# A change to a kernel

A Trainium2 kernel in raw Bass. Each change is traced through the code before it is run; then its result is given, and at the end why.

## The inputs

From the reference program:

~~~python
D_MODEL = 1024
BATCH = 1
SEQ = 512
DEPTH = 2
DEC_BATCH = 8
DEC_SEQ = 8
PAST_LEN = 4096
PAGE_SIZE = 128
N_MIXERS = 2
N_MLSTM = (DEPTH + 1) // 2
N_S5 = DEPTH // 2
M_HEADS = 8
QK_DIM = D_MODEL // 2
V_DIM = D_MODEL
DK = QK_DIM // M_HEADS
DV = V_DIM // M_HEADS
MLSTM_CHUNK = 64
IN_COLS = 2 * QK_DIM + 2 * V_DIM + 2 * M_HEADS
S5_GROUP = 16
S5_GROUPS = D_MODEL // S5_GROUP
S5_STATE = 64
DT_MIN = 0.001
DT_MAX = 0.1
D_FF = 4 * D_MODEL
EPS = 1e-6
kernel_name = "mlstm_s5_hybrid_decode_step"
~~~

The reference program's inputs, by name, type and shape:

~~~text
x_prompt: float32 [1, 512, 1024]
x_sample: float32 [8, 8, 1024]
state_mlstm_C: float32 [1, 8, 8, 64, 128]
state_mlstm_n: float32 [1, 8, 8, 64]
state_mlstm_m: float32 [1, 8, 8]
state_s5_re: float32 [1, 8, 64, 64]
state_s5_im: float32 [1, 8, 64, 64]
norm_mix_g: float32 [2, 1024]
norm_ffn_g: float32 [2, 1024]
norm_final_g: float32 [1024]
mlstm_w_in: float32 [1, 1024, 3088]
mlstm_b_i: float32 [1, 8]
mlstm_b_f: float32 [1, 8]
mlstm_head_norm_g: float32 [1, 1024]
mlstm_w_out: float32 [1, 1024, 1024]
s5_lambda_re: float32 [1, 64, 64]
s5_lambda_im: float32 [1, 64, 64]
s5_log_dt: float32 [1, 64]
s5_b_re: float32 [1, 64, 64, 16]
s5_b_im: float32 [1, 64, 64, 16]
s5_c_re: float32 [1, 64, 16, 64]
s5_c_im: float32 [1, 64, 16, 64]
s5_d: float32 [1, 1024]
s5_w_glu: float32 [1, 1024, 2048]
ffn_w_up: float32 [2, 1024, 4096]
ffn_w_down: float32 [2, 4096, 1024]
~~~

## The kernel

This version passes the check below. Parts that the changes do not touch are left out, as marked.

~~~python
from contextlib import ExitStack
import numpy as np
import concourse.bass as bass
from concourse import mybir
ALU = mybir.AluOpType
ACT = mybir.ActivationFunctionType
F32 = mybir.dt.float32
F32R = mybir.dt.float32r
P = 128
D = 1024
KT = D // P
B = 8
T = 8
TS = B * T
L = 512
N = TS + L
HN = N // 2
COLS = N // T
# ... lines 19 to 27 left out
SP = 64
GP = G // 2
# ... lines 30 to 73 left out
def build(nc, x_prompt, x_sample, st_C, st_n, st_m, st_re, st_im, g_mix, g_ffn, g_fin, w_in, b_i, b_f,
# ... lines 75 to 78 left out
    d_u = nc.dram_tensor("d_u", (T, GC, G, COLS), F32, kind="Internal").ap()
    d_y = nc.dram_tensor("d_y", (D, T, COLS), F32, kind="Internal").ap()
# ... lines 81 to 86 left out
    with ctx:
# ... lines 88 to 125 left out
        with ExitStack() as mixer:
# ... lines 127 to 137 left out
            Kblk = sb("Kblk", [TS, 2, B, DK], stack=mixer)
# ... lines 139 to 143 left out
            MB = sb("MB", [TS, B], stack=mixer)
# ... lines 145 to 152 left out
        with ExitStack() as s5_mem:
            EC = sb("EC", [P, GP, SP], stack=s5_mem)
            ES = sb("ES", [P, GP, SP], stack=s5_mem)
# ... lines 156 to 161 left out
            h0 = sb("h0", [P, 2, B, GP], stack=s5_mem)
# ... lines 163 to 171 left out
            with ExitStack() as buf_mem:
                buf_mem.enter_context(nc.sbuf_tensor("rbuf_tbuf", [P, 2, N], F32))
                hB = sb("hB", [P, 8, HN], stack=buf_mem)
            rowsel = ptmp[:, 0, 0:11 * GC]
            with ExitStack() as s5_run:
# ... lines 177 to 180 left out
                Hst = sb("Hst", [P, 2, 2, 4, COLS + 1], stack=s5_run)
                hP = sb("hP", [P, 2, GP], stack=s5_run)
                R2 = sb("R2", [P, COLS], stack=s5_run)
# ... lines 184 to 195 left out
        with ExitStack() as s5_a:
            U2 = sb("U2", [P, G, COLS], stack=s5_a)
# ... lines 198 to 201 left out
        hN = unat[:, 4, 0:2 * B * GP].rearrange("p (r b g) -> p r b g", r=2, b=B)
# ... lines 203 to 214 left out
        ps = ctx.enter_context(nc.psum_tensor("ps", [P, 8, 512], F32))
        def halves(ap):
            return ap.rearrange("p (n c) -> p n c", n=2)
        def steps(ap):
            return ap.rearrange("p (t b) -> p b t", t=T)
        def blocks(ap):
            return ap.rearrange("p (b t) -> p b t", t=T)
        pair_raw = (raw1[:], raw[:].rearrange("p s k c -> p (s k c)").rearrange("p (k c) -> p k c", c=2 * P))
        raw1_slabs = raw1[:].rearrange("p k c -> p (k c)").rearrange("p (s k c) -> p s k c", s=2, k=KT)
        def up_raw(slab):
            return raw1_slabs[:, behind(slab)] if behind(slab) in (0, 1) else raw[:, slab % 2]
        def quads(p):
            r = pair_raw[p % 2]
            return [r[:, 4 * k:4 * k + 4, m * P:(m + 1) * P] for m in range(2) for k in range(2)]
        def raw1_loads(p, extra=0):
            f, j = divmod(p, PAIRS_F)
            return 16 * (4 * f + j // 2 + 1 + extra)
        def pair_loads(p):
            return 16 * (p // 2 + 1) if p % 2 else raw1_loads(p)
        def two(w):
            return w.rearrange("p (h k) c -> p h k c", h=2)
        def slab_ps(s):
            return ps[:, 2 * s:2 * s + 2, 0:HN]
        def sems(names):
            return [ctx.enter_context(nc.semaphore(n)) for n in names.split()]
        (x_in, vec_in, lam_in, craw_in, nrow_in, gate_in, b_in, st5_in) = sems(
            "x_in vec_in lam_in craw_in nrow_in gate_in b_in st5_in")
        (dve_step, act_step, pool_step) = sems(
            "dve_step act_step pool_step")
        (const_done, xt_done, x_ready, vec_pe, vec_ready, lam_pe, lam_act, lam_dve, craw_pe, craw_ready) = sems(
            "const_done xt_done x_ready vec_pe vec_ready lam_pe lam_act lam_dve craw_pe craw_ready")
        (whi_done, w_ready, slab_done) = sems(
            "whi_done w_ready slab_done")
        (sq_done, sq0_done, sq7_done, acc_done, xhi_done, xg_ready, stat_done, rms_done, R_ready) = sems(
            "sq_done sq0_done sq7_done acc_done xhi_done xg_ready stat_done rms_done R_ready")
        (scaled, squared, hhi_done, hid_ready) = sems(
            "scaled squared hhi_done hid_ready")
        (gate_pe, gate_act, am_ready, q4_clear, q4_ready, m_ready, dec_rhs, tk_pe, ex_ready) = sems(
            "gate_pe gate_act am_ready q4_clear q4_ready m_ready dec_rhs tk_pe ex_ready")
        (att_const, kv_done, kv_act, kv_dve, osig_act, osig_ready, us_done, us_arg, us_exp, es_ready) = sems(
            "att_const kv_done kv_act kv_dve osig_act osig_ready us_done us_arg us_exp es_ready")
        (ub_out, s_done, exp_done, p1_done, p_done, p_masked) = sems(
            "ub_out s_done exp_done p1_done p_done p_masked")
        (qblk_ready, ncol_ready, pv3_done, pv_done, ot3_act, ot_act, ot_ready, ssq_done, ms_ready, rstd_ready, htok_ready,
         ht_done, hf_ready) = sems(
            "qblk_ready ncol_ready pv3_done pv_done ot3_act ot_act ot_ready ssq_done ms_ready rstd_ready htok_ready ht_done "
            "hf_ready")
        (kws_ready, upa_done, upb_done, cb_done, c_new, n_pe, n_rows) = sems(
            "kws_ready upa_done upb_done cb_done c_new n_pe n_rows")
        (bb_done, pool_pre, taps_done, kt_act, taps_set, taps_out, h0_act) = sems(
# ... lines 265 to 272 stand in the diff
            "fin_pe fin_act fin_ready xf_ready yt_done y_act y_dve y_out out_done")
        (pair_sums, hid_sums, x_added) = sems(
            "pair_sums hid_sums x_added")
        blk_in, ub_in, raw_in, ps_free, c_in, c_out, y2_out = (
            [ctx.enter_context(nc.semaphore(f"{n}{s}")) for s in range(2)]
            for n in ("blk_in", "ub_in", "raw_in", "ps_free", "c_in", "c_out", "y2_out"))
        u2_in = [ctx.enter_context(nc.semaphore(f"u2_in{j}")) for j in range(4)]
        mt_in = [ctx.enter_context(nc.semaphore(f"mt_in{j}")) for j in range(4)]
        u_out = yn_in = [ctx.enter_context(nc.semaphore(f"u_out_yn_in{k}")) for k in range(KT)]
        class Steps:
            def __init__(self, eng, own):
                self.eng, self.own, self.n = eng, own, 0
            def link(self, ins):
                self.n += 1
                ins.then_inc(self.own, 1)
                self.eng.wait_ge(self.own, self.n)
        def load_slab(sp, base, j, src):
            s = base % 2
            if base >= 2:
                sp.wait_ge(w_ready, split_no(base) - 2 + 2 * j)
            sp.dma_start(raw[:, s], src).then_inc(raw_in[s], 16)
        def split_hi(act, base, j):
            s = base % 2
            if base >= 2:
                act.wait_ge(slab_done, product_no(base) - 2 + 2 * j)
            act.wait_ge(raw_in[s], 16 * raw_no(base) + 16 * j)
            nc.scalar.activation(whi[:, s], raw[:, s], ACT.Copy).then_inc(whi_done, 1)
        def split_lo(dve, base, j):
            s = base % 2
            dve.wait_ge(whi_done, split_no(base) + 2 * j)
            nc.vector.tensor_tensor(wlo[:, s], raw[:, s], whi[:, s].bitcast(F32),
                                    ALU.subtract).then_inc(w_ready, 1)
        def product(pe, base, j, rhs, ready=None, ks=range(KT)):
            s = base % 2
            hi, lo = rhs
            if 0 in ks:
                pe.wait_ge(w_ready, split_no(base) + 2 * j)
                if base >= 2:
                    pe.wait_ge(ps_free[s], base // 2 + j)
            for k in ks:
                if ready:
                    pe.wait_ge(ready[0], ready[1] + k + 1)
                for n, (w, a) in enumerate(((whi, hi), (whi, lo), (wlo, hi))):
                    for c in range(2):
                        last = nc.tensor.matmul(ps[:, 2 * s + c, 0:HN], w[:, s, k, :],
                                                a[:, k, c * HN:(c + 1) * HN],
                                                start=(k == 0 and n == 0), stop=(k == KT - 1 and n == 2))
            if KT - 1 in ks:
                last.then_inc(slab_done, 1)
# ... lines 322 to 374 left out
        A2 = ps[:, 0].rearrange("p (r q c) -> p r q c", r=2, q=4)
        R2P = ps[:, 1, 0:COLS]
# ... lines 377 to 383 left out
        def _(sp):
# ... lines 385 to 393 left out
            with nc.allow_non_contiguous_dma(reason="80 numbers"):
                sp.dma_start(gs[:, M0:M0 + B], st_m[0].rearrange("b h -> h b")).then_inc(gate_in, 16)
# ... lines 396 to 434 left out
            with nc.allow_non_contiguous_dma(reason="72 numbers"):
                sp.dma_start(s_m[0].rearrange("b h -> h b"), gs[:, MPT:MPT + B]).then_inc(out_done, 16)
                sp.dma_start(p_m[0].rearrange("b h -> h b"), gs[:, MPT + B:MPT + B + 1]).then_inc(out_done, 16)
# ... lines 438 to 522 left out
            def load_u(j):
                for k in (2 * j, 2 * j + 1):
                    sp.wait_ge(u_out[k], 16 * T)
                g = slice(16 * j, 16 * j + 16)
                sp.dma_start(U2[:, g, :], d_u.rearrange("i c g b -> (i c) g b")[:, g]).then_inc(u2_in[j], 16)
            def store_u(k):
                sp.wait_ge(u_ready, k + 1)
                for i in range(T):
                    t = T - 1 - i
                    sp.dma_start(d_u[i, :, 8 * k:8 * k + 8].rearrange("c g b -> g c b"),
                                 unat[:, k % 6, t * COLS:(t + 1) * COLS]).then_inc(u_out[k], 16)
# ... lines 534 to 558 left out
            def store_y(n, steps):
                first, last = Y_GROUPS[n][0], Y_GROUPS[n][-1]
                sp.wait_ge(yev_ready, last + 1)
# ... lines 562 to 609 left out
        def _(pool):
# ... lines 611 to 630 left out
            own.link(nc.gpsimd.affine_select(out=MB[:], in_=MB[:], compare_op=ALU.is_ge, fill=0.0, base=0,
                                             pattern=[[-T, B]], channel_multiplier=1))
            own.link(nc.gpsimd.affine_select(out=MB[:], in_=MB[:], compare_op=ALU.is_ge, fill=0.0, base=T - 1,
                                             pattern=[[T, B]], channel_multiplier=-1))
            own.link(nc.gpsimd.tensor_copy(Msk[:].rearrange("s (b t) -> s b t", b=B),
                                           MB[:].unsqueeze(2).to_broadcast([TS, B, T])))
# ... lines 637 to 654 left out
            def keys(h):
# ... lines 656 to 663 left out
                nc.gpsimd.tensor_tensor(Kblk[:, s], Kws[0:TS, s, 0, :].unsqueeze(1).to_broadcast([TS, B, DK]),
                                        MB[:].unsqueeze(2).to_broadcast([TS, B, DK]), ALU.mult).then_inc(kws_ready, 1)
# ... lines 666 to 737 left out
                g = slice(4 * k, 4 * k + 4)
                c = [cT[:, ri, g, :].unsqueeze(2).to_broadcast([P, 4, T + 1, GC]) for ri in range(2)]
                a = [PW[:, v, :, g].rearrange("p j g -> p g j").unsqueeze(3).to_broadcast([P, 4, T + 1, GC]) for v in range(3)]
                tmp = [ptmp[:, i].rearrange("p (g j c) -> p g j c", g=4, c=GC) for i in range(2)]
                t = nc.gpsimd.tensor_tensor
                t(tmp[0], c[0], a[0], ALU.mult)
                own.link(t(tmp[1], c[1], a[1], ALU.mult))
                own.link(t(CA[:, 0, g], tmp[0], tmp[1], ALU.subtract))
                t(tmp[0], c[0], a[2], ALU.mult)
                own.link(t(tmp[1], c[1], a[0], ALU.mult))
                own.link(t(CA[:, 1, g], tmp[0], tmp[1], ALU.subtract))
            def gains(k, tmp=gtmp[:]):
                g = slice(4 * k, 4 * k + 4)
                v = [bb[:, ri, g, :].unsqueeze(2).to_broadcast([P, 4, T, GC]) for ri in range(2)]
                a = [PW[:, ri, 0:T, g].rearrange("p j g -> p g j").unsqueeze(3).to_broadcast([P, 4, T, GC]) for ri in range(2)]
                gs = gains_by[k % 2]
                re, im, tmp = (t.rearrange("p g (j c) -> p g j c", c=GC) for t in (gs[:, 0], gs[:, 1], tmp))
                t = nc.gpsimd.tensor_tensor
                if k:
                    pool.wait_ge(gs_ready, k)
                if k >= 2:
                    pool.wait_ge(gt_done, k - 1)
                t(re, v[0], a[0], ALU.mult)
                own.link(t(tmp, v[1], a[1], ALU.mult))
                own.link(t(re, re, tmp, ALU.subtract))
                t(im, v[0], a[1], ALU.mult)
                own.link(t(tmp, v[1], a[0], ALU.mult))
                t(im, im, tmp, ALU.add).then_inc(gs_ready, 1)
            gains(0, braw_row.rearrange("p (q c) -> p q c", q=4))
            pool.wait_ge(slab_done, product_no(PLAIN[1] + 7))
            own.link(nc.gpsimd.memset(bblk[:], 0.0))
            own.link(nc.gpsimd.memset(ktap[:, :, 0:PAD], 0.0))
            for g2 in range(2):
                hf = slice(g2 * SP, (g2 + 1) * SP)
                last = nc.gpsimd.tensor_copy(bblk[hf, :, :, g2, :], bb[hf])
            last.then_inc(bb_done, 1)
            pool.wait_ge(bb_done, 1)
            pool.wait_ge(hid_ready, HID0[1] - KT)
            gains(1)
            gains(2)
            pool.wait_ge(kt_act, 2)
            own_tap = ktap[:, :, PAD:PAD + GC]
            nc.gpsimd.tensor_tensor(own_tap, own_tap, dterm, ALU.add).then_inc(taps_set, 1)
            own.link(nc.gpsimd.memset(rowsel, 0.0))
            nc.gpsimd.memset(rowsel[:, 7 * GC:8 * GC], 1.0).then_inc(row_sel, 1)
            square_sums(pool, 2)
            pool.wait_ge(r2_pe, 1)
            own.link(nc.gpsimd.memset(Hst[:, :, :, :, B:B + 1], 0.0))
            nc.gpsimd.memset(rho[:, :, :, 0:1], 0.0).then_inc(s5_set, 1)
# ... lines 787 to 792 stand in the diff
            tmp = [GS[:, i // 2, 2 * (i % 2):2 * (i % 2) + 2, :].rearrange("p a b -> p (a b)").rearrange("p (b g) -> p b g", b=B)
                   for i in range(4)]
            cmul(tmp[2], tmp[3], a8, (h0[:, 0], h0[:, 1]), tmp)
            for ri in range(2):
                last = nc.gpsimd.tensor_tensor(hN[:, ri], hN[:, ri], tmp[2 + ri], ALU.add)
                if not ri:
                    own.link(last)
            last.then_inc(pool_pre, 1)
            pool.wait_ge(pool_pre, 1)
            square_sums(pool, 3)
            squares = hB[:].rearrange("p (s h) c -> p s (h c)", h=2)
            pool.wait_ge(sq0_done, KT + 2)
            nc.gpsimd.tensor_tensor(acc[:], squares[:, 0], squares[:, 1], ALU.add).then_inc(acc_done, 1)
            for k in range(2, 6):
                pool.wait_ge(sq0_done, KT + 1 + k)
                pool.wait_ge(acc_done, ACC0[4] + k - 1)
                nc.gpsimd.tensor_tensor(acc[:], acc[:], squares[:, k % 4], ALU.add).then_inc(acc_done, 1)
        @block.scalar
        def _(act):
            own = Steps(act, act_step)
            act.dma_start(lg[:, 0, :], lam_re[0].rearrange("(a b) p -> a (b p)", b=2)).then_inc(lam_in, 16)
            act.dma_start(lg[:, 1, :], lam_im[0].rearrange("(a b) p -> a (b p)", b=2)).then_inc(lam_in, 16)
            act.dma_start(dt2[:, 0, :], log_dt[0].rearrange("(a b) -> a b", b=2)).then_inc(lam_in, 16)
            for v, a in ((V_MIX0, g_mix), (V_FFN0, g_ffn), (V_HEAD, g_head), (V_SKIP, s5_d)):
                n = a.shape[0] * KT
                act.dma_start(vrow[v * KT:v * KT + n, :], a.rearrange("v (k p) -> (v k) p", p=P)).then_inc(vec_in, 16)
            act.dma_start(vrow[V_FIN * KT:(V_FIN + 1) * KT, :], g_fin.rearrange("(k p) -> k p", p=P)).then_inc(vec_in, 16)
            act.wait_ge(lam_in, 48)
            nc.scalar.activation(dt2[:, 1, :], dt2[:, 0, :], ACT.Exp).then_inc(lam_act, 1)
            act.wait_ge(lam_dve, 1)
            nc.scalar.activation(lg[:, 4, :], lg[:, 2, :], ACT.Exp)
            nc.scalar.activation(lg[:, 16, :], lg[:, 2, :], ACT.Exp, scale=float(T)).then_inc(lam_act, 1)
            act.wait_ge(lam_dve, 2)
            nc.scalar.activation(lg[:, 10:12, :], lg[:, 7:9, :], ACT.Sin).then_inc(lam_act, 1)
            split_hi(act, 0, 0)
            act.wait_ge(vec_ready, 1)
            for k in range(KT):
                prep_hi(act, k, 0, 0, 0, V_MIX0)
                nc.scalar.activation(sq0[k], x[:, k], ACT.Square).then_inc(sq0_done, 1)
                if k == 3:
                    split_hi(act, 1, 0)
            rms(act, 0)
            split_hi(act, 2, 0)
            split_hi(act, 3, 0)
            split_hi(act, 4, 0)
            act.wait_ge(gate_pe, 1)
            gz = halves(gw[:, GT1, :])
            act.wait_ge(gate_in, 48)
            own.link(nc.scalar.activation(gz, ps[0:8, 6:8, 0:HN], ACT.Abs, bias=gs[:, BF:BF + 1]))
# ... lines 842 to 846 left out
            nc.scalar.activation(gs[:, DEC:DEC + B], gs[:, DEC:DEC + B], ACT.Exp).then_inc(gate_act, 1)
# ... lines 848 to 854 left out
            nc.scalar.activation(TK[0:TS, 0, :], ps[0:TS, 4, 0:P], ACT.Copy)
            own.link(nc.scalar.activation(TK[:, 1:5, :], ps[:, 5, :].rearrange("p (i c) -> p i c", i=NB), ACT.Copy))
            nc.scalar.activation(EX[:], TK[:, :, 32:P], ACT.Exp).then_inc(ex_ready, 1)
            own.link(nc.scalar.activation(dcy[0:DK], ps[0:DK, 6, 0:64].rearrange("p (h b c) -> p h b c", h=H, c=2)[:, :, :, 0], ACT.Copy))
            nc.scalar.activation(dcy[DK:P], ps[DK:P, 6, 0:64].rearrange("p (h b c) -> p h b c", h=H, c=2)[:, :, :, 1],
                                 ACT.Copy).then_inc(ex_ready, 1)
# ... lines 861 to 868 left out
            for i in range(0, 12, 2):
                act.wait_ge(kv_done, i + 1)
                r = 2 * (i % 4)
                if i < 4:
                    nc.scalar.activation(Ktok[:, 1:5, i, :], ps[:, r, :].rearrange("p (i c) -> p i c", i=NB), ACT.Copy)
                    nc.scalar.activation(Ktok[0:TS, 0, i, :], ps[0:TS, r + 1, 0:P], ACT.Copy).then_inc(kv_act, 1)
                else:
                    nc.scalar.activation(Vtok[:, 1:5, i - 4, 0:DV], ps[:, r, :].rearrange("p (i c) -> p i c", i=NB), ACT.Copy)
                    nc.scalar.activation(Vtok[0:TS, 0, i - 4, 0:DV], ps[0:TS, r + 1, 0:P], ACT.Copy).then_inc(kv_act, 1)
# ... lines 878 to 886 left out
            def head_hi(h):
                act.wait_ge(hf_ready, h + 1)
                nc.scalar.activation(hid_hi[:, h], qkvo[:, 16 + h], ACT.Copy).then_inc(hhi_done, 1)
# ... lines 890 to 894 left out
            for h in range(H + 1):
# ... lines 896 to 904 left out
                if h < H:
# ... lines 906 to 908 left out
                    nc.scalar.activation(OT[:, 1:4, :], ps[:, 4, 0:3 * E1].rearrange("p (i c) -> p i c", i=3),
                                         ACT.Copy).then_inc(ot3_act, 1)
                    act.wait_ge(pv_done, h + 1)
                    nc.scalar.activation(OT[:, 4, :], ps[:, 5, 0:E1], ACT.Copy)
                    nc.scalar.activation(Is[:], ps[0:TS, 5, 2 * E1:3 * E1], ACT.Copy, scale=EX[0:TS, 0, 64 + h:65 + h]).then_inc(ot_act, 1)
# ... lines 914 to 916 left out
            nc.scalar.activation(TK[0:32, 0, :], ps[0:32, 6, 256:384], ACT.Copy)
            nc.scalar.activation(TK[0:H, 1, 0:DK], ps[0:H, 7, 0:DK], ACT.Copy).then_inc(n_rows, 1)
# ... lines 919 to 930 left out
            def gains_out(k):
                s = k % 2
                act.wait_ge(gt_done, k + 1)
                if k >= 2:
                    act.wait_ge(v_done, k - 1)
                elif k == 1:
                    for t in (2, 3):
                        act.wait_ge(u_out[t], 16 * T)
                nc.scalar.activation(GT[s].rearrange("p (r q) c -> p r (q c)", r=2), ps[:, GB[k]:GB[k] + 2, :],
                                     ACT.Copy).then_inc(gt_ready, 1)
            def plain_act():
                for f in (2, 3):
                    up, down = PLAIN[f - 2], PLAIN[f - 2] + 8
                    with act.Fori(0, 4) as j:
                        for q in range(2):
                            up_act(up + q, j, 8 * f + q + 2 * j)
                            nc.scalar.activation(tile(hid_hi, q + 2 * j), qbuf[:], ACT.Copy).then_inc(hhi_done, 1)
# ... lines 948 to 956 left out
                nc.scalar.activation(h0[:].rearrange("p r b g -> p (r b g)"), ps[:, 4, :], ACT.Copy).then_inc(h0_act, 1)
                for r in range(2):
                    nc.scalar.activation(ktap[:, 4 * r:4 * r + 4, PAD:TAPS], ps[:, 6 + r, :].rearrange("p (k c) -> p k c", k=4),
                                         ACT.Copy).then_inc(kt_act, 1)
# ... lines 961 to 964 left out
            def up_hi(slab):
# ... lines 966 to 972 left out
                nc.scalar.activation(whi[:, slab % 2], up_raw(slab), ACT.Copy).then_inc(whi_done, 1)
            def a11_hi(p):
# ... lines 975 to 977 left out
                nc.scalar.activation(wx_hi[:, 0], quads(p)[0], ACT.Copy).then_inc(whi_done, 1)
            def s12_hi(p):
# ... lines 980 to 982 left out
                nc.scalar.activation(two(whi[:, 1]), wsum[:, 0:2], ACT.Copy).then_inc(whi_done, 1)
            def s34_hi(p):
# ... lines 985 to 987 left out
                nc.scalar.activation(wx_hi[:, 1:3], wsum[:, 2:4], ACT.Copy).then_inc(whi_done, 1)
            def a2_hi(p):
                b, j = divmod(p, PAIRS_F)
                act.wait_ge(slab_done, pair_product(p - 1, 7) if j else product_no(UP[b] + 7))
                nc.scalar.activation(two(whi[:, 0]), pair_raw[p % 2][:, 4:8].rearrange("p k (m c) -> p m k c", m=2),
                                     ACT.Copy).then_inc(whi_done, 1)
# ... lines 994 to 1001 left out
            def block_act(b):
                l, f = layer(b)
                for e in range(8):
# ... lines 1005 to 1018 left out
                    if e % 2 == 0:
                        if f or kk:
                            act.wait_ge(hid_ready, hid_count(b, kk - 1, 3))
                        nc.scalar.activation(hB[:, 0:2].rearrange("p n c -> p (n c)"), tbuf[:], ACT.Square).then_inc(squared, 1)
                        act.wait_ge(squared, tile_count(b, e))
                        nc.scalar.activation(hB_hi[:, kk, 0], hB[:, 1], ACT.Copy)
                        act.wait_ge(hid_sums, 8 * b + 2 * kk + 1)
                        nc.scalar.activation(hB_hi[:, kk, 3], hB[:, 4], ACT.Copy).then_inc(hhi_done, 1)
                    else:
                        nc.scalar.activation(hB[:, 2:4].rearrange("p n c -> p (n c)"), tbuf[:], ACT.Square).then_inc(squared, 1)
                        act.wait_ge(squared, tile_count(b, e))
                        nc.scalar.activation(hB_hi[:, kk, 1:3], hB[:, 2:4], ACT.Copy).then_inc(hhi_done, 1)
                        act.wait_ge(hid_sums, 8 * b + 2 * kk + 2)
                        nc.scalar.activation(hB_hi[:, kk, 4:7], hB[:, 5:8], ACT.Copy).then_inc(hhi_done, 1)
                    if e == 6:
                        s34_hi(4 * b)
                for j in range(3):
                    p = 4 * b + j + 1
                    a11_hi(p)
                    s12_hi(p)
                    s34_hi(p)
                    a2_hi(p)
                    if b == 5:
                        for k in (2 * j, 2 * j + 1):
                            final_tile(k)
                if b < 5:
                    up_hi(UP[b] + 8)
                    up_hi(UP[b] + 9)
            act.wait_ge(out_done, 16 * 11)
            for s in range(2):
                act.wait_ge(c_out[s], 16 * 3 * 4)
            for b in range(2):
                block_act(b)
            plain_act()
            def y_hi(k):
                act.wait_ge(yn_in[k], 16 * T + 16)
                nc.scalar.activation(blocks(hid_hi[:, k]), steps(yv[k]), ACT.Copy).then_inc(hhi_done, 1)
            act.wait_ge(r2_pe, 1)
            nc.scalar.activation(R2[:], ps[:, 6, 0:COLS], ACT.Sqrt, bias=eps[:, 0:1], scale=1.0 / D).then_inc(r2_act, 1)
            def columns(k):
                g, s = slice(4 * k, 4 * k + 4), k % 2
                if k >= 2:
                    act.wait_ge(hst_ready, k - 1)
                    nc.scalar.activation(hP[:, :, 4 * k - 8:4 * k - 4], Hst[:, s, :, :, COLS], ACT.Copy)
                nc.scalar.activation(rho[:, s, :, 1:SP], s5s[:, MAG8, g].unsqueeze(2).to_broadcast([P, 4, SP - 1]), ACT.Copy)
                if k >= 2:
                    act.wait_ge(sy_done, k - 1)
                nc.scalar.activation(Hst[:, s, :, :, 0:B], h0[:, :, :, g].rearrange("p r b g -> p r g b"),
                                     ACT.Copy).then_inc(cols_ready, 1)
            act.wait_ge(s5_set, 1)
            columns(0)
            columns(1)
# ... lines 1071 to 1076 stand in the diff
                    k = i - 1
                    act.wait_ge(sy_done, k + 1)
                    if k + 2 < KT:
                        columns(k + 2)
                    nc.scalar.activation(U2[:, 8 * k:8 * k + 8, :].rearrange("p (q a) b -> p a q b", a=2),
                                         ps[:, 6:8, 0:4 * COLS].rearrange("p a (q b) -> p a q b", q=4),
                                         ACT.Gelu_apprx_tanh).then_inc(yev_ready, 1)
                    if k == KT - 1:
                        act.wait_ge(yev_ready, KT)
                        for n in range(4, T):
                            act.dma_start(d_y[k * P:(k + 1) * P].rearrange("(g c) t b -> t c g b", c=GC)[n],
                                          U2[n * GC:(n + 1) * GC, 8 * k:8 * k + 8, :]).then_inc(y7_out, 16)
                if i == KT:
                    act.wait_ge(hst_ready, KT)
                    for k in range(KT - 2, KT):
                        last = nc.scalar.activation(hP[:, :, 4 * k:4 * k + 4], Hst[:, k % 2, :, :, COLS], ACT.Copy)
                    last.then_inc(cols_ready, 1)
                for k in Y_TILES.get(i, ()):
                    y_hi(k)
            act.wait_ge(ssend_pe, 1)
            nc.scalar.activation(srow[:].rearrange("p a b -> p (a b)"), ps[:, 4, :], ACT.Copy)
            nc.scalar.activation(prow[:], ps[0:2 * GP, 5, 0:P], ACT.Copy).then_inc(ssend_rows, 1)
            with act.Fori(0, 4) as j:
                for q in range(2):
                    base = I_GLU + 2 * q
                    split_hi(act, base + 2, 2 * j)
                    act.wait_ge(slab_done, product_no(base) + 4 * j)
                    act.wait_ge(ps_free[0], I_GLU // 2 + 1 + q + 2 * j)
                    nc.scalar.activation(halves(gbuf[:]), slab_ps(1), ACT.Tanh, scale=0.5).then_inc(ps_free[1], 1)
                    split_hi(act, base + 3, 2 * j)
                    prep_hi(act, q, j, 3, 2, V_FFN1)
            for b in range(2, 6):
                block_act(b)
            final_tile(6)
            final_tile(7)
            act.wait_ge(fin_pe, 1)
            nc.scalar.activation(fin[0:TS, 0:1], ps[0:TS, 4, 0:1], ACT.Sqrt, bias=eps[0:TS, 0:1], scale=1.0 / D)
            nc.scalar.activation(fin[:, 1:5], ps[:, 4, 2:10:2], ACT.Sqrt, bias=eps[:, 0:1], scale=1.0 / D).then_inc(fin_act, 1)
            act.wait_ge(fin_ready, 1)
            for i in range(5):
                n = TS if i == 0 else P
                act.wait_ge(yt_done, i + 1)
                nc.scalar.activation(finished[i][:, 0:512], ps[0:n, YB[i], :], ACT.Copy, scale=fin[0:n, i:i + 1]).then_inc(y_act, 1)
        @block.vector
        def _(dve):
            own = Steps(dve, dve_step)
            V = nc.vector
            lr, li, lrdt, lidt, mag, t6, t9, t19 = (lg[:, n, :] for n in (0, 1, 2, 3, 4, 6, 9, 19))
            dve.wait_ge(lam_act, 1)
# ... lines 1126 to 1186 left out
            V.tensor_copy(gs[:, MPT:MPT + B], gw[:, MM, T - 1:TS:T])
            V.tensor_copy(gs[:, MPT + B:MPT + B + 1], gw[:, MM, N - 1:N])
            own.link(V.tensor_tensor(u, gw[:, BC, :], gw[:, MM, :], ALU.subtract))
            own.link(V.tensor_tensor(Q4[0:8, :], gw[:, LI, :], gw[:, BC, :], ALU.subtract))
            own.link(V.tensor_tensor(gw[:, GT2, 0:TS].rearrange("h (b t) -> h b t", b=B),
                                     Q4[0:8, 0:TS].rearrange("h (b t) -> h b t", b=B),
                                     u[:, T - 1:TS:T].unsqueeze(2).to_broadcast([8, B, T]), ALU.add))
# ... lines 1194 to 1196 left out
            own.link(V.tensor_tensor(gw[:, GT1, 0:TS].rearrange("h (b t) -> h b t", b=B),
                                     u[:, 0:TS].rearrange("h (b t) -> h b t", b=B),
                                     gs[:, M0:M0 + B].unsqueeze(2).to_broadcast([8, B, T]), ALU.add))
            V.tensor_tensor(gs[:, DEC:DEC + B], u[:, T - 1:TS:T], gs[:, M0:M0 + B], ALU.add).then_inc(m_ready, 1)
# ... lines 1201 to 1245 left out
            V.tensor_tensor(gw[:, LF, 0:64].rearrange("k (h b) -> k h b", h=H),
                            ident[0:8, 0:8].unsqueeze(2).to_broadcast([8, H, B]),
                            gs[:, DEC:DEC + B].unsqueeze(1).to_broadcast([8, H, B]), ALU.mult).then_inc(dec_rhs, 1)
# ... lines 1249 to 1359 left out
            def plain_dve():
# ... lines 1361 to 1376 left out
                for k in range(KT):
# ... lines 1378 to 1383 left out
                    if k >= 6:
                        dve.wait_ge(u_out[k - 6], 16 * T)
# ... lines 1386 to 1491 left out
                        add_product(p, 2)
                    if j == 0:
                        sum_1(p + 1)
                        add_product(p, 3)
                        add_product(p, 4)
                        sum_3(p + 1)
                        a11_lo(p + 1)
                        add_product(p, 5)
                        sum_2(p + 1)
                        add_product(p, 6)
                        sum_4(p + 1)
                        s12_lo(p + 1)
                        continue
                    if j < 3:
                        sum_1(p + 1)
                        sum_3(p + 1)
                    add_product(p, 3)
                    if j < 3:
                        a11_lo(p + 1)
                        sum_2(p + 1)
                    add_product(p, 4)
                    if j < 3:
                        sum_4(p + 1)
                    elif b < 5:
                        up_lo(UP[b] + 8)
                    add_product(p, 5)
                    if j < 3:
                        s12_lo(p + 1)
                    add_product(p, 6)
                add_product(4 * b + 3, 7)
                if b < 5:
                    up_lo(UP[b] + 9)
            for b in range(2):
                block_dve(b)
            plain_dve()
            dve.wait_ge(r2_act, 1)
            V.reciprocal(R2P, R2[:]).then_inc(r2_ready, 1)
            dve.wait_ge(r2_ready, 1)
            def normalised(k):
                dve.wait_ge(u2_in[k // 2], 16)
                u = U2[:, 8 * k:8 * k + 8, :]
                V.tensor_tensor(u, u, R2P.unsqueeze(1).to_broadcast([P, 8, COLS]), ALU.mult).then_inc(un_ready, 1)
            normalised(0)
            normalised(1)
            def states(k):
                g, s = slice(4 * k, 4 * k + 4), k % 2
                c, sn = (e[:, g].unsqueeze(1).to_broadcast([P, 2, 4, SP]) for e in (EC, ES))
                v = ps[:, 4:6, 0:4 * COLS].rearrange("p r (q c) -> p r q c", q=4)
                flat = lambda ap: ap.rearrange("p q c -> p (q c)")
                dve.wait_ge(v_done, k + 1)
# ... lines 1542 to 1551 stand in the diff
                dve.wait_ge(cols_ready, k + 1)
                V.tensor_tensor_scan(flat(A2[:, 1]), flat(rho[:, s]), flat(A2[:, 1]), 0.0, ALU.mult, ALU.add)
                own.link(V.tensor_tensor_scan(flat(A2[:, 0]), flat(rho[:, s]), flat(A2[:, 0]), 0.0, ALU.mult, ALU.add))
                own.link(V.tensor_tensor(rot[:], A2, c, ALU.mult))
                own.link(V.tensor_tensor(A2, A2, sn, ALU.mult))
                if k >= 2:
                    dve.wait_ge(sy_done, k - 1)
                V.tensor_tensor(Hst[:, s, 0, :, B + 1:], rot[:, 1], A2[:, 0], ALU.subtract)
                V.tensor_tensor(Hst[:, s, 1, :, B + 1:], rot[:, 0], A2[:, 1], ALU.add).then_inc(hst_ready, 1)
            def y_lo(k):
                dve.wait_ge(hhi_done, HID0[1] - KT + 1 + k)
                dve.wait_ge(sy_done, 6 if k < 4 else 8)
                V.tensor_tensor(blocks(hid_lo[:, k]), steps(yv[k]), blocks(hid_hi[:, k].bitcast(F32)), ALU.subtract).then_inc(hid_ready, 1)
            dve.wait_ge(s5_set, 1)
            for i in range(KT):
                states(i)
                if i + 2 < KT:
                    normalised(i + 2)
            for i in range(2):
                split_lo(dve, I_GLU + i, 0)
                for k in range(4 * i, 4 * i + 4):
                    y_lo(k)
            with dve.Fori(0, 4) as j:
                for q in range(2):
                    base = I_GLU + 2 * q
                    split_lo(dve, base + 2, 2 * j)
                    dve.wait_ge(ps_free[1], base // 2 + 1 + 2 * j)
                    V.tensor_scalar(sbuf[:], gbuf[:], 1.0, 0.5, ALU.add, ALU.mult).then_inc(sig_done, 1)
                    split_lo(dve, base + 3, 2 * j)
                    dve.wait_ge(sig_done, 1 + q + 2 * j)
                    dve.wait_ge(slab_done, product_no(base) + 1 + 4 * j)
                    V.tensor_tensor(halves(tb2[:]), slab_ps(0), halves(sbuf[:]), ALU.mult).then_inc(glu_done, 1)
                    dve.wait_ge(glu_done, 1 + q + 2 * j)
                    k = q + 2 * j
                    V.tensor_tensor(tile(x, k), tile(x, k), tb2[:], ALU.add).then_inc(ps_free[0], 1)
                    prep_lo(dve, k, 2, V_FFN1)
            for b in range(2, 6):
                block_dve(b)
            last_squares(dve, 4)
            dve.wait_ge(fin_act, 1)
            V.reciprocal(fin[0:TS, 0:1], fin[0:TS, 0:1])
            V.reciprocal(fin[:, 1:5], fin[:, 1:5]).then_inc(fin_ready, 1)
            dve.wait_ge(fin_ready, 1)
            for i in range(5):
                n = TS if i == 0 else P
                dve.wait_ge(yt_done, i + 1)
                V.tensor_scalar(finished[i][:, 512:1024], ps[0:n, YB[i] + 1, :], fin[0:n, i:i + 1], None, ALU.mult).then_inc(y_dve, 1)
        @block.tensor
        def _(pe):
# ... lines 1601 to 1791 left out
            def taps():
                pe.wait_ge(bb_done, 1)
                pe.wait_ge(gt_ready, 1)
# ... lines 1795 to 1806 left out
            def gains_turn(k):
                pe.wait_ge(gs_ready, k + 1)
                if k == 1:
                    pe.wait_ge(kt_act, 2)
                elif k >= 2:
                    pe.wait_ge(gt_ready, k)
# ... lines 1813 to 1815 left out
                last.then_inc(gt_done, 1)
# ... lines 1817 to 1855 left out
                    product(pe, up + 1, 0, xg)
                    with pe.Fori(0, 3) as j:
                        for q in range(2):
                            product(pe, up + 2 + q, j, xg)
                else:
                    with pe.Fori(0, 4) as j:
                        for q in range(2):
                            product(pe, up + q, j, xg)
                for j in range(4):
                    p = 4 * b + j
                    X, Y, Z = (ps[:, b, 0:HN] for b in (4 + p % 2, 6, 7))
                    pe.wait_ge(w_ready, pair_split(p, 1))
                    if p >= 2:
                        pe.wait_ge(x_added, PRODUCTS * (p - 1))
                    if j == 0:
                        for k in range(4):
                            pe.wait_ge(hid_ready, hid_count(b, k, 1))
                            last = quad_product(X, a11, B11, True, (k,))
                        last.then_inc(slab_done, 1)
                    else:
                        quad_product(X, a11, B11, True).then_inc(slab_done, 1)
                    pe.wait_ge(w_ready, pair_split(p, 2))
                    if p:
                        pe.wait_ge(x_added, PRODUCTS * (p - 1) + 6)
                    quad_product(Z, s1, T1, True).then_inc(slab_done, 1)
                    pe.wait_ge(x_added, PRODUCTS * p + 1)
                    if j == 0:
                        quad_product(X, s2, T2, False, range(3), True)
                        pe.wait_ge(w_ready, pair_split(p, 4))
                        quad_product(Y, a12, B21, True, range(3))
                        pe.wait_ge(x_added, PRODUCTS * p + 2)
                        quad_product(Z, s4, B22, False, range(3), True)
                        pe.wait_ge(hid_ready, hid_count(b, 3, 3))
                        quad_product(X, s2, T2, False, (3,), True).then_inc(slab_done, 1)
                        quad_product(Y, a12, B21, False, (3,)).then_inc(slab_done, 1)
                    else:
                        quad_product(X, s2, T2, False, range(4), True).then_inc(slab_done, 1)
                        pe.wait_ge(w_ready, pair_split(p, 4))
                        quad_product(Y, a12, B21, True).then_inc(slab_done, 1)
                    pe.wait_ge(x_added, PRODUCTS * p + 3)
                    quad_product(X, s3, T3, False, range(4), True).then_inc(slab_done, 1)
                    quad_product(Z, s4, B22, False, (3,) if j == 0 else range(4), True).then_inc(slab_done, 1)
                    pe.wait_ge(x_added, PRODUCTS * p + 5)
                    quad_product(X, a22, T4, False, range(4), True).then_inc(slab_done, 1)
            for b in range(2):
                block_pe(b)
            plain_pe()
            def block_sums(k):
                s = k % 2
# ... lines 1905 to 1910 stand in the diff
                        for g2 in range(2):
                            hf = slice(g2 * SP, (g2 + 1) * SP)
                            last = nc.tensor.matmul(ps[hf, 4 + ri, q * COLS:(q + 1) * COLS], GT[s][:, 4 * ri + q, hf],
                                                    U2[:, 8 * k + 2 * q + g2, :], start=True, stop=True)
                last.then_inc(v_done, 1)
            def keep_busy(n):
                for _ in range(n):
                    nc.tensor.transpose(ps[:, 7, 4 * COLS:4 * COLS + P], ident[:], ident[:])
            def own_taps(k):
                if k:
                    pe.wait_ge(yev_ready, k)
                keep_busy(FILL.get(k, 0))
                pe.wait_ge(mt_in[k // 2], 16 * T)
                for q in range(4):
                    for g2 in range(2):
                        for hf in (slice(0, 64), slice(64, P)):
                            nc.tensor.matmul(ps[hf, 6 + g2, q * COLS:(q + 1) * COLS], taps_of[k][:, 2 * q + g2, hf],
                                             U2[:, 8 * k + 2 * q + g2, :], start=(q == 0), stop=False, skip_group_check=True)
            def state_taps(k):
                s = k % 2
                pe.wait_ge(hst_ready, k + 1)
                pe.wait_ge(cols_ready, k + 1)
                for q in range(4):
                    for ri in range(2):
                        for g2 in range(2):
                            st = slice(g2 * SP, (g2 + 1) * SP)
                            last = nc.tensor.matmul(ps[:, 6 + g2, q * COLS:(q + 1) * COLS],
                                                    CA[st, ri, 4 * k + q, 1:T + 1, :].rearrange("p j c -> p (j c)"),
                                                    Hst[st, s, ri, q, 0:COLS], start=False, stop=(ri == 1 and q == 3), skip_group_check=True)
                last.then_inc(sy_done, 1)
            pe.wait_ge(acc_done, ACC0[3])
            pe.wait_ge(row_sel, 1)
            pe.wait_ge(gt_ready, 2)
            for a in (acc, R):
                if a is R:
                    pe.wait_ge(sq7_done, 1)
                for i in range(T):
                    hf, c = slice(i // 4 * 64, i // 4 * 64 + 64), (7 - i % 4) * GC
                    last = nc.tensor.matmul(ps[hf, 6, 0:COLS], rowsel[:, c:c + 64], a[:, T - 1 - i::T],
                                            start=(i % 4 == 0 and a is acc), stop=(i % 4 == 3 and a is R))
            last.then_inc(r2_pe, 1)
            pe.wait_ge(ps_free[0], I_GLU // 2 + 1)
            pe.wait_ge(ps_free[1], I_GLU // 2)
            pe.wait_ge(h0_act, 1)
            pe.wait_ge(r2_act, 1)
            keep_busy(14)
            for i in range(KT + 1):
                if i < KT:
                    block_sums(i)
# ... lines 1960 to 1972 left out
            pe.wait_ge(cols_ready, KT + 1)
            for i in range(4):
                nc.tensor.transpose(ps[:, 4, i * P:(i + 1) * P], hN[:, i // 2].rearrange("p b g -> p (b g)")[:, i % 2 * P:(i % 2 + 1) * P], ident[:])
# ... lines 1976 to 2017 left out
_OUTS = [(1, L, D), (B, T, D), (1, 1, H, DK, DV), (1, 1, H, DK), (1, 1, H), (1, 1, G, SP), (1, 1, G, SP),
         (1, B, H, DK, DV), (1, B, H, DK), (1, B, H), (1, B, G, SP), (1, B, G, SP)]
# ... lines 2020 to 2033 left out
~~~

## The check

Each version is built for the chip and then run in the instruction-level simulator with its race detector on. The run must end, and the outputs must be finite and agree with the reference within bounds. A version can fail by a data race, a semaphore race, a deadlock, NaN or inf, wrong values, a read of memory that it has not written, or a refusal by the build. The simulator fills memory that was never written with NaN and refuses most reads of bytes that still belong to an earlier tile. The race detector takes semaphore waits and drains, with what follows from them, as order. Queue order serves between TensorE's matmuls and transposes, except in the row-tile case below; on another engine it does not order a compute instruction's write after an earlier compute instruction's read, whatever the distance. It also counts as data races, when nothing orders them, two engines on one PSUM bank and 32-partition quadrant, reads included; two matmuls from different row tiles of one tiling mode into one bank and quadrant; and two Pool instructions in which different Q7 cores both read or both write the same 16 partitions, the cores being counted from each operand's start partition. A wait on an engine's compute instruction covers its earlier compute instructions. Most reads of SBUF or PSUM bytes last written under another tensor's name are refused, padding included.

## Change 1, to the kernel above

~~~diff
--- before.py
+++ after.py
@@ -265,8 +265,8 @@
             "bb_done pool_pre taps_done kt_act taps_set taps_out h0_act")
         (u_ready, y7_out, row_sel, r2_pe, r2_act, r2_ready, un_ready) = sems(
             "u_ready y7_out row_sel r2_pe r2_act r2_ready un_ready")
-        (s5_set, gs_ready, gt_done, gt_ready, v_done, h_ready, cols_ready, hst_ready, sy_done, yev_ready) = sems(
-            "s5_set gs_ready gt_done gt_ready v_done h_ready cols_ready hst_ready sy_done yev_ready")
+        (s5_set, gs_ready, gt_done, gt_ready, v_done, h_ready, cols_ready, hst_ready, sy_done, yev_ready, hn_act) = sems(
+            "s5_set gs_ready gt_done gt_ready v_done h_ready cols_ready hst_ready sy_done yev_ready hn_act")
         (ssend_pe, ssend_rows, sig_done, glu_done) = sems(
             "ssend_pe ssend_rows sig_done glu_done")
         (fin_pe, fin_act, fin_ready, xf_ready, yt_done, y_act, y_dve, y_out, out_done) = sems(
@@ -787,6 +787,7 @@
             for k in range(3, KT):
                 gains(k)
             pool.wait_ge(h_ready, KT)
+            pool.wait_ge(hn_act, KT)
             pool.wait_ge(gt_done, KT)
             pool.wait_ge(gs_ready, KT)
             a8 = [PW[:, ri, T:T + 1, :].to_broadcast([P, B, GP]) for ri in range(2)]
@@ -1071,6 +1072,13 @@
             split_hi(act, I_GLU, 0)
             split_hi(act, I_GLU + 1, 0)
             for i in range(KT + 1):
+                if i < KT:
+                    v = ps[:, 4:6, 0:4 * COLS].rearrange("p r (q c) -> p r q c", q=4)
+                    if i == 0:
+                        act.wait_ge(u_out[4], 16 * T)
+                    act.wait_ge(h_ready, i + 1)
+                    nc.scalar.activation(hN[:, :, :, 4 * i:4 * i + 4].rearrange("p r b g -> p r g b"), v[:, :, :, 0:B],
+                                         ACT.Copy).then_inc(hn_act, 1)
                 if 0 < i < KT - 1:
                     gains_out(i + 1)
                 if i:
@@ -1542,10 +1550,7 @@
                 if k:
                     dve.wait_ge(hst_ready, k)
                 V.tensor_tensor(rot[:], v[:, :, :, B:COLS], c, ALU.mult)
-                V.tensor_tensor(A2, v[:, :, :, B:COLS], sn, ALU.mult)
-                if k == 0:
-                    dve.wait_ge(u_out[4], 16 * T)
-                V.tensor_copy(hN[:, :, :, g].rearrange("p r b g -> p r g b"), v[:, :, :, 0:B]).then_inc(h_ready, 1)
+                V.tensor_tensor(A2, v[:, :, :, B:COLS], sn, ALU.mult).then_inc(h_ready, 1)
                 dve.wait_ge(h_ready, k + 1)
                 V.tensor_tensor(A2[:, 1], rot[:, 0], A2[:, 1], ALU.add)
                 own.link(V.tensor_tensor(A2[:, 0], rot[:, 1], A2[:, 0], ALU.subtract))
@@ -1905,6 +1910,7 @@
                 pe.wait_ge(gt_ready, k + 1)
                 if k:
                     pe.wait_ge(h_ready, k)
+                    pe.wait_ge(hn_act, k)
                 pe.wait_ge(un_ready, k + 1)
                 for q in range(4):
                     for ri in range(2):
~~~

### Trace

1. Hunks, in order.
- Semaphores: `hn_act` is added. 
- Pool: `pool.wait_ge(hn_act, KT)` is added before the final arithmetic on `hN`. 
- ACT: for i = 0..7 it waits for `h_ready` and copies `v[:, :, :, 0:B]` (PSUM banks 4, 5) to `hN` (slot 4 of `unat`), incrementing `hn_act`. At i = 0 it also waits for `u_out[4]`. 
- DVE `states`: it loses this copy and the `u_out[4]` wait, and `h_ready` moves to the product into `A2` (bank 0). 
- PE `block_sums`: `pe.wait_ge(hn_act, k)` is added for k > 0.

2. Name and count. The printed groups total 122 named semaphores before the change, plus 14 in the paired lists, 4 + 4 for `u2_in` and `mt_in`, and 8 shared by `u_out`/`yn_in`. That makes 152, and the change gives 153. The Trainium skill's overview states 256 per NeuronCore. How many of these the builder holds back is not shown, and one more is a small step.

3. Operand legality. KT = 8, B = 8, GP = 32 and COLS = 576/8 = 72. The input is [128, 2, 4, 8] with element steps 512, 72, 1 in PSUM. The output `hN[:, :, :, 4*i:4*i+4]` rearranged is [128, 2, 4, 8] with steps 256, 1, 32. Both have three free dims, equal shapes and type F32. ScalarE may read PSUM and write SBUF. `hN` takes 512 of the 576 columns of slot 4. `columns` already reads `h0` with that r/g/b arrangement.

4. Does ACT read banks 4 and 5 after PE has written them? `block_sums(k)` ends in `v_done`. DVE does `dve.wait_ge(v_done, k + 1)`, multiplies, and increments `h_ready` to k+1. ACT waits `act.wait_ge(h_ready, i + 1)`. For i = 0 that is 1, for i = 4 it is 5, for i = 7 it is 8. The chain PE → DVE → ACT is made of waits, so the data is present.

5. Can DVE and ACT meet in one bank? DVE reads banks 4 and 5 twice per k, for `rot` and then for `A2`. The increment is on the second read and covers the first. After it, DVE works on `A2` (bank 0), `rot`, `rho` and `Hst`, and `normalised` reads R2P in bank 1. The next DVE read of banks 4 and 5 needs `v_done` at k+2, hence `block_sums(k+1)`, hence `hn_act` at k+1. No overlap is left, reads against reads included.

6. Can PE overwrite while ACT reads? `block_sums(1)` waits `h_ready` 1 and `hn_act` 1; `block_sums(4)` waits 4 and 4; `block_sums(7)` waits 7 and 7. After the loop PE transposes `hN` into bank 4 behind `pe.wait_ge(cols_ready, KT + 1)`. That increment is ACT's at i = 8, after all eight copies in ACT order, so it covers them. `own_taps`, `state_taps` and `keep_busy` use banks 6 and 7. The values of `GB` are left out; for k ≥ 2, banks 4 and 5 would have collided with the block sums already.

7. DVE's own dependencies. Formerly `h_ready` sat on the copy behind the two products; now it sits on the second product. `dve.wait_ge(h_ready, k + 1)` still follows before `A2[:, 1]` is read and rewritten, and `rot` is covered as an earlier instruction. `own.link` counts are unchanged, since the removed copy was not linked. `g` still serves `c` and `sn`.

8. The moved `u_out[4]` wait. Slot 4 of `unat` is read by the eight stores of `store_u(4)`, each adding 16, and `16 * T` = 128 means that all have landed. ACT now waits before its first write to `hN`; later writes follow on the same queue. The earlier DVE write of slot 4 is ordered through `u_ready`, the store and this semaphore. What else used DVE's wait? The printed DVE writes in `states` go to PSUM, `rot` and `Hst`; no other slot-4 write by DVE is visible there.

9. Is that wait a semaphore race, as `u_out = yn_in`? `yn_in[4]` is raised again to 144 by the load of y tile 4. That load needs stored y tile 4, which depends on `yev_ready` 5, made by ACT at i = 5. ACT's wait at i = 0 lies before that, so only the store increments can meet 128. The `hn_act` increments come from ACT alone, in order, and reset nowhere printed.

10. Readers of `hN`. Pool waits both `h_ready` 8 and the new `hn_act` 8 before adding to `hN[:, ri]`. Its scratch `tmp` in `GS` is unrelated to ACT's copy. The PE transposes come after `cols_ready`; the wait for Pool's result is in lines not shown, and those are untouched. Bytes are read under the name `unat`, as they are written.

11. Deadlock, first trips. PE waits `gt_ready` 2 before the loop, so `gains_out(0)` and `(1)` are done and do not hang on the new waits. ACT has issued `columns(0)` and `columns(1)` too. At i = 0 PE runs `block_sums(0)` with `un_ready` 1, DVE gives `h_ready` 1, ACT gives `hn_act` 1. At i = 1 ACT waits `h_ready` 2: `block_sums(1)` needs `gt_ready` 2, `h_ready` 1, `hn_act` 1 and `un_ready` 2, all available. ACT then does `gains_out(2)`, which gives `gt_ready` 3, waits `sy_done` 1 and does `columns(2)`.

12. Middle and last trips. At i = 4 ACT needs `h_ready` 5. DVE needs `hst_ready` 4, whose `states(3)` needs `cols_ready` 4 from ACT's trip 2. `block_sums(4)` needs `gt_ready` 5 from `gains_out(4)` in ACT's trip 3, and `un_ready` 5 from `normalised(4)` after `states(2)`. At i = 7 it needs `gt_ready` 8 from trip 6 and `cols_ready` 7 from trip 5. At i = 8 no new wait is met.

13. Could PE's order close a cycle? `block_sums(i)` is printed first in PE's trip i. `own_taps(i)` waits `yev_ready` i, which follows `state_taps(i-1)`. Lines 1960 to 1972 are left out; with `state_taps(i-1)` and `own_taps(i)` after `block_sums(i)`, as the KT + 1 trips suggest, PE reaches `block_sums(i)` without anything from ACT's trip i. A `gains_turn(i+2)` in trip i would need `gt_ready` i+2 from ACT's trip i, which needs `h_ready` i+1, hence `block_sums(i)`, already issued, and `gt_done` i+2 from `gains_turn(i+1)`. No cycle appears.

14. Weighing. Values are the same fp32 copies, and every moved access has a wait. The riskiest access is ACT's read of banks 4 and 5, closed on the DVE side by `act.wait_ge(h_ready, i + 1)` and on the PE side by `pe.wait_ge(hn_act, k)`. The remaining doubt is in the unprinted PE loop and what else shares slot 4. The forecast is a pass.

Verdict before the run: it passes the check (chance of passing: 88 in 100).

### Result

The version passed the check. It also gave the right result on a Trainium2 chip.

## Why change 1 passed

A near version failed with a data race:

~~~text
PsumBankConflict: PSUM bank conflict (core 0): Activation READ(ps) and the earlier DVE READ(ps) both use PSUM bank 4, partitions 0-31, and nothing orders them: the earlier instruction is DVE instruction #673 and engine Activation is only synchronized with DVE instructions through #670.
Prior Instruction I-4294 : DVE TensorTensor out=[dt.float32@ps_set:[[4096, 128], [1, 512]]] in=[dt.float32@ps_set+2056:[[4096, 128], [512, 2], [72, 4], [1, 64]], dt.float32@ES_set:[[2048, 128], [0, 2], [1, 256]]] op=AluOpType.mult  update:S[h_ready]++1
[cut]
~~~

From that version to this one:

~~~diff
--- before.py
+++ after.py
@@ -1077,5 +1077,5 @@
                     if i == 0:
                         act.wait_ge(u_out[4], 16 * T)
-                    act.wait_ge(v_done, i + 1)
+                    act.wait_ge(h_ready, i + 1)
                     nc.scalar.activation(hN[:, :, :, 4 * i:4 * i + 4].rearrange("p r b g -> p r g b"), v[:, :, :, 0:B],
                                          ACT.Copy).then_inc(hn_act, 1)
~~~

The easiest place to break is PSUM banks 4 and 5, which DVE and ACT now both read. In the old kernel the two products and the copy into `hN` were all on DVE, so no two engines read those banks together. The change moves the copy to ACT. `act.wait_ge(h_ready, i + 1)` holds it until DVE's second product, `V.tensor_tensor(A2, v[:, :, :, B:COLS], sn, ALU.mult).then_inc(h_ready, 1)`, completes; a wait on that increment also covers the earlier `rot` product. DVE's next reads of these banks need `v_done` k+2, hence `block_sums(k+1)`, which `pe.wait_ge(hn_act, k)` holds (with k+1 in that call) until ACT has read.

The near version waited on `v_done` instead, the same event that starts DVE's products. Its message names that pair: an Activation read of `ps` and DVE #673, the product that reads with `ES_set` and updates `h_ready`, both in bank 4, partitions 0-31, with ACT ordered only through #670. The only line that differs is that wait.

The rule is in the check and the message: two engines on one bank and quadrant must be ordered, reads included. The PSUM page of the Trainium skill measures read against read of ScalarE and VectorE as a real `PSUM_COLLISION`. The near version has no chip run shown; this version gave the right result on one.

The trace in hindsight. The forecast was right. Step 5 decided it: `h_ready` sits on the second read, and the next DVE reads wait behind `hn_act`. Steps 4 and 6 close the write sides. Recounted: 152 semaphores before and 153 after, `cols_ready` 9 at i = 8, and the trips of steps 11 and 12. Step 6 rested on a guess about `GB`, step 13 on the left-out PE loop, step 2 on how many semaphores the builder holds back, and step 8 on what else uses slot 4. The pass settles these for this build: no collision through `GB`, no cycle, enough semaphores and no conflict reported on slot 4.

To carry over. When a read of PSUM moves to another engine, check that it is ordered against the old engine's reads of the same bank and quadrant, for instance by a wait on the last of them, and not just behind the matmul that wrote the data. Check too that the next matmul into those banks waits for the moved read.
